# A change to a kernel

A Trainium2 kernel in raw Bass for eight cores. Each change is traced through the code before it is run; then its result is given, and at the end why.

## The inputs

From the reference program:

~~~python
D_MODEL = 2048
BATCH = 4
SEQ = 2048
DEPTH = 1
DEC_BATCH = 128
DEC_SEQ = 8
CHUNK = 128
A_WIDTH = 1024
A_GROUPS = 4
A_GROUP_DIM = A_WIDTH // A_GROUPS
B_WIDTH = 1024
CONV_W = 3
N_MEM = 256
X_HEADS = 4
X_HEAD_DIM = D_MODEL // X_HEADS
D_FF = 4 * D_MODEL
EPS = 1e-6
IN_WIDTHS = (A_WIDTH, A_WIDTH, B_WIDTH, B_WIDTH, B_WIDTH, D_MODEL, D_MODEL)
IN_WIDTH = sum(IN_WIDTHS)
IN_SPLITS = tuple(int(s) for s in np.cumsum(IN_WIDTHS)[:-1])
def setup_inputs(seed: int = 0) -> dict:
    key = jax.random.key(seed)
    ks = jax.random.split(key, 32)
    f32 = jnp.float32
    def nrm(k, shape, scale=1.0):
        return jax.random.normal(k, shape, f32) * scale
    def gain(k, shape):
        return 1.0 + 0.1 * jax.random.normal(k, shape, f32)
    return {
        "x_prompt": nrm(ks[0], (BATCH, SEQ, D_MODEL)),
        "x_sample": nrm(ks[1], (DEC_BATCH, DEC_SEQ, D_MODEL)),
        "state_conv": nrm(ks[2], (DEPTH, DEC_BATCH, CONV_W - 1, B_WIDTH)),
        "cache_mem_k": nrm(ks[3], (DEPTH, DEC_BATCH, N_MEM, X_HEADS, X_HEAD_DIM)),
        "cache_mem_v": nrm(ks[4], (DEPTH, DEC_BATCH, N_MEM, X_HEADS, X_HEAD_DIM)),
        "mem_prompt": nrm(ks[5], (BATCH, N_MEM, D_MODEL)),
        "norm_mix_g": gain(ks[6], (DEPTH, D_MODEL)),
        "w_in": nrm(ks[7], (DEPTH, D_MODEL, IN_WIDTH), D_MODEL ** -0.5),
        "ln_v_g": gain(ks[8], (DEPTH, A_WIDTH)),
        "ln_v_b": nrm(ks[9], (DEPTH, A_WIDTH), 0.02),
        "w_spatial": nrm(ks[10], (DEPTH, A_GROUPS, CHUNK, CHUNK), CHUNK ** -0.5),
        "b_spatial": gain(ks[11], (DEPTH, A_GROUPS, CHUNK)),
        "conv_w": nrm(ks[12], (DEPTH, CONV_W, B_WIDTH), CONV_W ** -0.5),
        "w_branch_a": nrm(ks[13], (DEPTH, A_WIDTH, D_MODEL), A_WIDTH ** -0.5),
        "w_branch_b": nrm(ks[14], (DEPTH, B_WIDTH, D_MODEL), B_WIDTH ** -0.5),
        "w_mix_out": nrm(ks[15], (DEPTH, D_MODEL, D_MODEL), D_MODEL ** -0.5),
        "norm_x_g": gain(ks[16], (DEPTH, D_MODEL)),
        "norm_mem_g": gain(ks[17], (DEPTH, D_MODEL)),
        "w_q": nrm(ks[18], (DEPTH, D_MODEL, D_MODEL), D_MODEL ** -0.5),
        "w_k": nrm(ks[19], (DEPTH, D_MODEL, D_MODEL), D_MODEL ** -0.5),
        "w_v": nrm(ks[20], (DEPTH, D_MODEL, D_MODEL), D_MODEL ** -0.5),
        "w_x_out": nrm(ks[21], (DEPTH, D_MODEL, D_MODEL), D_MODEL ** -0.5),
        "norm_mlp_g": gain(ks[22], (DEPTH, D_MODEL)),
        "w_up": nrm(ks[23], (DEPTH, D_MODEL, D_FF), D_MODEL ** -0.5),
        "w_down": nrm(ks[24], (DEPTH, D_FF, D_MODEL), D_FF ** -0.5),
        "norm_final_g": gain(ks[25], (D_MODEL,)),
    }
~~~

## The kernel

This version passes the check below. Parts that the changes do not touch are left out, as marked.

~~~python
import numpy as np
from contextlib import ExitStack
import concourse.bass as bass
import concourse.mybir as mybir
from concourse.bass_utils import run_bass_kernel_spmd
F32 = mybir.dt.float32
BF16 = mybir.dt.bfloat16
I32 = mybir.dt.int32
AF = mybir.ActivationFunctionType
ALU = mybir.AluOpType
AX = mybir.AxisListType
NCORES = 8
P = 128
D = 2048
KC = 16
NPR = 1024
NSM = 128
TO = NPR + NSM
TX = TO + 2
NT = 3
NW = TO // NT
AW = 1024
EPS = 1e-6
OFF_U, OFF_V, OFF_B, OFF_C, OFF_XIN, OFF_GA, OFF_GB = 0, 1024, 2048, 3072, 4096, 5120, 7168
SCALE = 512 ** -0.5
NB = 3
NKV = 11
SLAB = 4096
BLK = 1024
TH = TO // 2
TQ = TH // 2
PRODS = (2, 5, 1, 4, 3, 7, 6)
KFIRST = 6
V_AFTER = {"cx1": 0, "bu0": 1, "bu1": 2, "bu2": 3, "bu3": 4, "bu4": 5, "bu5": 6, "bu6": 7}
CXBU = ["cx0", "cx1"] + [n for c in range(6) for n in ("bu%d" % c, "cx%d" % (c + 2))] + ["bu6", "bu7"]
def pe_order():
    o = [("x", k) for k in range(KC)]
    for s in range(3):
        for ti in range(9):
            if s or ti >= 7:
                o.append(("v", s, ti))
            if (s, ti) == (1, 3):
                o += [("rb", 0, 0), ("rb", 0, 1)]
            if (s, ti) == (1, 5):
                o.append(("rb", 0, 2))
            if s == 2 and ti < 4:
                o.append(("ms", ti))
            if (s, ti) == (2, 7):
                o.append(("mb",))
    for n in CXBU:
        c = int(n[2])
        o += [("C", c), ("I", c)] if n[:2] == "cx" else [("B", c), ("Z", c), ("U", c)]
        if n in V_AFTER:
            o += [("V", V_AFTER[n], 0), ("V", V_AFTER[n], 1)]
    o += [("K", n) for n in range(2 * KFIRST)]
    for jj in range(8):
        j = 2 * jj
        o += [("gm", h, jj, i) for h in range(2) for i in PRODS]
        if jj < 8 - KFIRST:
            o += [("K", j + 2 * KFIRST), ("K", j + 2 * KFIRST + 1)]
        o += [("BA", j), ("BB", j), ("BA", j + 1), ("BB", j + 1)]
    for k in range(KC):
        o.append(("mix", k))
        if k:
            o.append(("st", 1, k - 1))
    o += [("qs",), ("st", 1, 15), ("qse",)]
    for c in range(4):
        o.append(("q", 0, c))
        o += [("k", 0, b) for b in range((0, 7, 10, 13)[c], (7, 10, 13, 16)[c])]
    o += [("sp", 0, p) for p in range(4)]
    for h in range(1, 4):
        n_vv = (0, 2, 2, 2, 2, 2, 3, 3) if h > 1 else (0, 0, 0, 4, 3, 3, 3, 3)
        o.append(("ss", h - 1))
        for i in range(8):
            o.append(("q" if i % 2 else "qa", h, i // 2))
            if i == 0:
                o.append(("ts", h - 1))
            if h == 1 and i in (1, 2):
                o.append(("tp", 0, i - 1))
            o += [("vv", h - 1, b) for b in range(sum(n_vv[:i]), sum(n_vv[:i + 1]))]
# ... lines 81 to 100 left out
    for fg in range(4):
        if fg:
            o += [("up", fg, j) for j in range(KC)]
        for m in range(8):
            for i in PRODS:
                if i == 6 and fg == 3 and m:
                    o.append(("st3", m - 1))
                o.append(("dm", fg, m, i))
    o += [("st3", 7)] + [("rbf", t) for t in range(NT)]
    return o
def act_order():
# ... lines 112 to 124 left out
    for c in range(8):
        o += [(n, c) for n in ("cs", "t0", "t0s", "pl", "pss")]
        if c:
            o += [("Vb", c - 1, 0), ("Vo", c - 1), ("Vb", c - 1, 1)]
    o += [("Vb", 7, 0), ("Vo", 7), ("Vb", 7, 1)]
    for jj in range(8):
        j = 2 * jj
# ... lines 132 to 152 left out
def dve_order():
    o = [("c", i) for i in range(4)] + [("X", k) for k in range(KC)]
    o += [("rc", 0), ("dg", 0), ("dgh",), ("c", 4), ("c", 5), ("rr",)]
    o += [("mn", q) for q in range(4)] + [("mrc",), ("mdg",)]
    o += [("ln", i) for i in range(9)]
    def tiles(*ts):
        return [(n, t) for t in ts for n in (("lg", "lb") if t < 8 else ("lg", "lf", "lb"))]
    def cx(c):
        return [("t1", c), ("t1h", c)], [(n, c) for n in ("p01", "p2", "ps", "ph", "a1", "a1s", "a2", "a2s", "cr")]
    for n in CXBU:
        c = int(n[2])
        if n[:2] == "cx":
            a, b = cx(c)
            if c == 0:
                o += tiles(0, 1) + a + tiles(2, 3) + b + tiles(4)
            elif c == 1:
                o += a + tiles(5, 6) + b + tiles(7, 8)
            else:
                o += a + b
        else:
            o += [(m, c) for m in ("yb", "z01", "z2", "zr", "zs", "zrs", "ya")]
    todo = [("rp", 0), ("rp", 1), ("rp", 2)] + [("xp2", k) for k in range(KC)]
    todo += [(n, c) for c in range(8) for n in ("x1", "x5", "x2", "x3", "x4")]
    step = -(-len(todo) // (2 * KFIRST - 1))
    for n in range(2 * KFIRST):
        if n:
            o += [("Kb", n - 1), ("Ko", n - 1)]
        o += todo[step * n:step * (n + 1)]
    o += [("Kb", 2 * KFIRST - 1), ("Ko", 2 * KFIRST - 1)] + [(n, 0, 0) for n in ("gwp", "gw1", "gw3", "gw4")]
    for jj in range(8):
        j = 2 * jj
        o += [(n, 0, jj) for n in ("ge5", "gt1", "gt4", "g21")]
        o += [("gwp", 1, jj), ("gw1", 1, jj)]
        o += [(n, 0, jj) for n in ("gt3", "g12", "gt7", "n11")] + [("gw3", 1, jj), ("gw4", 1, jj)]
        o += [(n, 0, jj) for n in ("gt6", "n22")]
        o += [(n, 1, jj) for n in ("ge5", "gt1", "gt4", "g21", "gt3", "g12", "gt7", "n11", "gt6", "n22")]
        if jj < 8 - KFIRST:
            n = j + 2 * KFIRST
            o += [("Kb", n), ("Ko", n), ("Kb", n + 1), ("Ko", n + 1)]
        o += [("ma", j), ("mc", j), ("mm", j), ("ma", j + 1)]
        if jj < 7:
            o += [(n, 0, jj + 1) for n in ("gwp", "gw1", "gw3", "gw4")]
        o += [("mc", j + 1), ("mm", j + 1)]
    o += [("r1", k) for k in range(KC)] + [("rc", 1)]
    o += [("qs",)] + [("q", 0, c) for c in range(4)]
    for p in range(4):
        o += [("mx", 0, p), ("nm", 0, p)]
    for h in range(1, 4):
        o += [("smx", h - 1), ("snm", h - 1)]
        if h == 1:
            o.append(("ri", 0))
        o += [("sri", h - 1), ("spn", h - 1)]
        if h == 1:
            o.append(("pn", 0))
        o += [("q", h, c) for c in range(4)]
        o += [("pvc", h - 1, 1), ("mx", h, 0), ("nm", h, 0), ("pvc", h - 1, 3)]
        for k in range(KC):
# ... lines 210 to 220 left out
    for fg in range(4):
# ... lines 222 to 230 left out
        for m in range(8):
# ... lines 232 to 234 left out
                o += [("wp", fg, m + 1), ("w1", fg, m + 1)]
            o += [("d7", fg, m), ("d6", fg, m)]
            if fg == 3 and m:
                o.append(("ss", m - 1))
    o += [("ss", 7), ("rc", 3)] + [("dgt", t) for t in range(NT)] + [("yt", t) for t in range(NT)]
    o += [("y", k) for k in range(1, KC)]
    return o
def slab_order():
    o = [(("v", s), "w_vx", s, ("v", max(s - 1, 0), 8)) for s in range(4)]
    for n in CXBU:
        c = int(n[2])
        if n[:2] == "cx":
            o.append((("cx", c), "w_cx", c, ("I", c)))
        else:
            o.append((("bu", c), "w_bu", c, ("U", c)))
        if n in V_AFTER:
            s = V_AFTER[n]
            o.append((("V", s), "w_v", s, ("V", s, 1)))
    o += [(("K", s), "w_k", s, ("K", 2 * s + 1)) for s in range(KFIRST)]
    for jj in range(8):
        o += [(("G", h, jj), ("w_ga", "w_gb")[h], jj, ("gm", h, jj, 6)) for h in range(2)]
        if jj < 8 - KFIRST:
            s = jj + KFIRST
            o.append((("K", s), "w_k", s, ("K", 2 * s + 1)))
        o.append((("AB", jj), "w_ab", jj, ("BB", 2 * jj + 1)))
    o += [(("mix", s), "w_mix", s, ("mix", 2 * s + 1)) for s in range(8)]
    o += [(("q", 0, i), "w_q", i, ("q", 0, 2 * i + 1)) for i in range(2)]
    for h in range(1, 4):
        o += [(("q", h, i), "w_q", 2 * h + i, ("q", h, 2 * i + 1)) for i in range(2)]
        o += [(("xo", h - 1, i), "w_xo", 2 * (h - 1) + i, ("xo", h - 1, 8 * i + 7)) for i in range(2)]
    o += [(("xo", 3, i), "w_xo", 6 + i, ("xs", 1)) for i in range(2)]
    for fg in range(4):
        o += [(("up", fg, i), "w_up", 8 * fg + i, ("up", fg, 2 * i + 1)) for i in range(8)]
        o += [(("down", fg, i), "w_down", 8 * fg + i, ("dm", fg, i, 6)) for i in range(8)]
    return o
def set_units():
    o = []
    for u in pe_order():
        n = u[0]
        if n == "C":
            o.append((u, "dve", ("t1h", u[1])))
        elif n == "I":
# ... lines 277 to 279 left out
        elif n == "U":
            o.append((u, "dve", ("ya", u[1])))
        elif n in ("BA", "BB"):
            o.append((u, "dve", ("ma" if n == "BA" else "mc", u[1])))
        elif n == "mix":
            o.append((u, "dve", ("r1", u[1])))
        elif n == "qa" or (n == "q" and u[1] == 0):
            o.append((("q", u[1], u[2]), "dve", ("q", u[1], u[2])))
        elif n == "sp" and u[1] == 0 and u[2] != 2:
            o.append((u, "act", ("ex", 0, 2 * u[2] + 1)))
        elif n == "pv":
# ... lines 291 to 298 left out
def build_program():
    nc = bass.Bass("TRN2", target_bir_lowering=False, dynamic_dma_scratch_size=8192)
    def din(name, shape):
        return nc.dram_tensor(name, list(shape), F32, kind="ExternalInput").ap()
    def dout(name, shape):
        return nc.dram_tensor(name, list(shape), F32, kind="ExternalOutput").ap()
    xT = din("xT", [KC, P, TX])
    sconv = din("sconv", [P, 8, 32])
    ck = din("ck", [4, 16, P, 1024])
    cv = din("cv", [4, 16, P, 1024])
    mem = din("mem", [P, KC, 256])
    W = {n: din(n, [cnt, P, SLAB]) for n, cnt in (
        ("w_vx", 4), ("w_cx", 8), ("w_bu", 8), ("w_ga", 8), ("w_gb", 8), ("w_ab", 8), ("w_k", 8), ("w_v", 8),
        ("w_mix", 8), ("w_q", 8), ("w_xo", 8), ("w_up", 32), ("w_down", 32))}
    gains = din("gains", [P, 5, KC])
# ... lines 314 to 325 left out
    PE = {n: i + 1 for i, n in enumerate(pe_order())}
    ACT = {n: i + 1 for i, n in enumerate(act_order())}
    DVE = {n: i + 1 for i, n in enumerate(dve_order())}
    slabs = slab_order()
    slab_at = {s[0]: i for i, s in enumerate(slabs)}
    first_up = slab_at["up", 0, 0]
    first_gate, first_mix = slab_at["G", 0, 0], slab_at["mix", 0]
    slab_slot = []
    for i in range(len(slabs)):
        if first_gate <= i < first_mix:
            slab_slot.append((first_gate + (i - first_gate) % 2) % NB)
# ... lines 337 to 342 left out
    def slab_in(i):
        return 16 * sum(slab_slot[j] == slab_slot[i] for j in range(2, i + 1))
    def slab_before(i):
        return max(j for j in range(i) if slab_slot[j] == slab_slot[i])
    def v_number(s, ti):
        return ti - 7 if s == 0 else 2 + 9 * (s - 1) + ti
    def v_bank_reader(n):
        if n < 6:
            return ("vs", 0, n)
        m = n - 6
        return ("vs", 0, 7 + m) if m < 2 else ("vs", 1 + (m - 2) // 9, (m - 2) % 9)
# ... lines 354 to 361 left out
    with es:
        def sb(name, shape, dt=F32):
            return es.enter_context(nc.sbuf_tensor(name, list(shape), dt))
        def pst(name, shape, dt=F32):
            return es.enter_context(nc.psum_tensor(name, list(shape), dt))
        BIG = sb("BIG", [P, 16 * TX // 2 + 16 * TO // 2])
        X = BIG[:, 0:8 * TX].bitcast(BF16).rearrange("p (k t) -> p k t", k=KC)
        Y = BIG[:, 8 * TX:8 * TX + 8 * TO].bitcast(BF16).rearrange("p (k t) -> p k t", k=KC)
        R = BIG[:, 0:16 * TO].rearrange("p (k t) -> p k t", k=KC)
# ... lines 371 to 373 left out
        M = Mb.rearrange("p (k t) -> p k t", k=KC)
        H = M
        Q = Mb[:, 0:4 * TO].rearrange("p (c t) -> p c t", c=4)
        O = Mb[:, 4 * TO:8 * TO].rearrange("p (c t) -> p c t", c=4)
        pn = Mb[:, 8 * TO:8 * TO + 2048].rearrange("p (t m) -> p t m", t=8)
        expf = Mr[:, 5632:7680].rearrange("p (t m) -> p t m", t=8)
        PT = Mb[:, 15360:15360 + 2 * TO].rearrange("p (a t) -> p a t", a=2)
# ... lines 381 to 392 left out
        G = Zr[:, 3200:3200 + 4 * TO].rearrange("p (q t) -> p q t", q=4)
        UW = sb("UW", [P, 4096 + 2308 + 1536 + 256])
        Ur = UW[:, 0:4096]
        mst = Ur[:, :].rearrange("p (k m) -> p k m", k=KC)
        KT = Ur[:, 0:2048].bitcast(BF16).rearrange("p (k m) -> p k m", k=KC)
        Vb = Ur[:, 2048:4096].bitcast(BF16).rearrange("p (a d) -> p a d", a=2)
        HS = UW[:, 0:12 * TH].bitcast(BF16).rearrange("p (c q t) -> p c q t", c=8, q=3)
        tu = UW[:, 12 * TH:12 * TH + TO]
        sqsm = Ur[:, 2 * TO:2 * TO + 1024].bitcast(BF16).rearrange("p (k t) -> p k t", k=KC)
        wbuf = sb("wbuf", [P, NB, SLAB], BF16)
        S = UW[:, 4096:6404]
# ... lines 404 to 417 left out
        CA = UW[:, 6404:7940]
# ... lines 419 to 422 left out
        KX = sb("KX", [P, 2048])
        XS = [r[:, TQ * i:TQ * (i + 1)].bitcast(BF16) for r, n in (
# ... lines 425 to 453 left out
        PS = pst("PS", [P, 8, 512])
# ... lines 455 to 460 left out
        def sem(name):
            return es.enter_context(nc.semaphore(name))
        pe_unit, act_op, dve_op = sem("pe_unit"), sem("act_op"), sem("dve_op")
# ... lines 464 to 468 left out
        xs_in = [sem("xs_in%d" % b) for b in range(3)]
        xr_in = [sem("xr_in%d" % k) for k in range(KC)]
        kst_out = sem("kst_out")
        chunkv_out, conv_out, y_out = sem("chunkv_out"), sem("conv_out"), sem("y_out")
        block = es.enter_context(nc.Block())
        def t3(ap):
            return ap.rearrange("p (a t) -> p a t", a=NT)
        def q2(ap):
            return ap.rearrange("p (a t) -> p a t", a=2)
        def twice(ap):
            return ap.unsqueeze(1).to_broadcast([P, 2, 2, TQ])
        def h_of(j):
            return j // 2 + 8 * (j % 2)
        def gbank(h, i):
            b = {2: 0, 4: 0, 6: 0, 5: 2, 3: 2, 1: 4, 7: 4}[i]
            b = b if h == 0 or b == 2 else 4 - b
            return PS[:, b:b + 2, 0:TQ]
        def ghalf(h, nt, half):
            return q2(G[:, 2 * nt + h, half * TH:(half + 1) * TH])
        def vb_of(s, ti):
            return vbank[ti] if s == 0 and ti < 7 else vbank[v_number(s, ti) % 6]
        def v_cols(s):
            return slice(0, 512) if s == 0 else slice(256 + 256 * s, 512 + 256 * s)
        def acc_of(u):
            return acc[set_at[u] % 2]
        def sp_bank(h, p):
            return mb[1][:, :] if h or p == 2 else acc_of(("sp", h, p))[:, 0, :]
        @block.sync
        def _(e):
            e.dma_start(out=gn[:, :, :], in_=gains[:, :, :]).then_inc(gn_in, 16)
            for k in range(KC):
                if k == 3:
                    e.dma_start(out=ident_f[:, :], in_=ident[:, :]).then_inc(ident_in, 16)
                if k >= 3:
                    e.wait_ge(act_op, ACT["sq", 0, k - 3])
                    e.wait_ge(dve_op, DVE["X", k - 3])
                e.dma_start(out=xs[k % 3], in_=xT[k, :, :]).then_inc(xs_in[k % 3], 16)
            e.dma_start(out=mst, in_=mem[:, :, :]).then_inc(mem_in, 16)
            for dst, src in ((cw[:, :, :], cwt[:, :, :]), (sconvT, sconv[:, :, :]),
                             (bspb.rearrange("p g t -> p (g t)").unsqueeze(1), bsp[0:1, :].partition_broadcast(P))):
                e.dma_start(out=dst, in_=src).then_inc(const_in, 16)
            e.dma_start(out=lng.unsqueeze(1), in_=lnv[0:1, :].partition_broadcast(P)).then_inc(lnv_in, 16)
            e.dma_start(out=lnb.unsqueeze(1), in_=lnv[1:2, :].partition_broadcast(P)).then_inc(lnv_in, 16)
            e.wait_ge(dve_op, DVE["lf", 8])
            e.dma_start(out=chunkv_o[:, :], in_=vraw[:, 8, :]).then_inc(chunkv_out, 16)
            for s in range(8):
                e.wait_ge(act_op, ACT["Vo", s])
                e.dma_start(out=mv_o[:, s * 256:(s + 1) * 256], in_=kst).then_inc(kst_out, 16)
            e.wait_ge(act_op, ACT["pss", 7])
            e.dma_start(out=convp_o[:, :, :], in_=pl[:, :, :]).then_inc(conv_out, 16)
            e.dma_start(out=convs_o[:, :, :, :], in_=pss).then_inc(conv_out, 16)
            for m in range(8):
                e.wait_ge(dve_op, DVE["Ko", 2 * m + 1])
                e.dma_start(out=mk_o[:, 2 * m:2 * m + 2, :], in_=kso[:, 2 * m:2 * m + 2, :]).then_inc(kst_out, 16)
            e.wait_ge(pe_unit, PE["gm", 1, 7, 6])
            for k in range(8):
                e.dma_start(out=R[:, k, :], in_=xT[k, :, 0:TO]).then_inc(xr_in[k], 16)
            e.wait_ge(pe_unit, PE["BB", 15])
            for k in range(8, KC):
                e.dma_start(out=R[:, k, :], in_=xT[k, :, 0:TO]).then_inc(xr_in[k], 16)
            for k in range(KC):
                e.wait_ge(dve_op, DVE["y", k] if k else DVE["yt", NT - 1])
                e.dma_start(out=y_o[k, :, :], in_=R[:, k, :]).then_inc(y_out, 16)
            e.wait_ge(y_out, 16 * KC)
            e.wait_ge(conv_out, 32)
            e.wait_ge(chunkv_out, 16)
            e.wait_ge(kst_out, 16 * 16)
        @block.gpsimd
        def _(e):
            for i in range(4):
                if i >= 2:
                    e.wait_ge(dve_op, DVE["X", 3 * i - 5])
                e.dma_start(out=wbuf[:, i // 2, (i % 2) * 2048:(i % 2) * 2048 + 2048],
                            in_=W["w_vx"][i // 2, :, (i % 2) * 2048:(i % 2) * 2048 + 2048]).then_inc(v_in[i], 16)
            e.wait_ge(dve_op, DVE["X", 8])
            loads = []
            for i, (name, w, row, last) in enumerate(slabs):
                if i < 2:
                    continue
                need = PE[slabs[slab_before(i)][3]] if i >= NB else 0
                if first_mix <= i < first_mix + NB and slab_slot[i] == gsum_slot:
                    need = PE["gm", 1, 7, 1]
                loads.append((need, i, "w", i))
            for i, u in enumerate(kv_units):
                need = PE[kv_units[i - NKV]] if i >= NKV else PE["mix", i // 3]
                loads.append((need, PE[u], u[0], i))
            for need, _, what, i in sorted(loads, key=lambda x: (x[0], x[2] != "w", x[1])):
                if need:
                    e.wait_ge(pe_unit, need)
                if what == "w" and i == NB:
                    e.dma_start(out=WsT, in_=wsp[:, :, :, :]).then_inc(wsp_in, 16)
                    e.dma_start(out=triu_b, in_=triu[:, :]).then_inc(wsp_in, 16)
# ... lines 561 to 570 left out
        def _(e):
            def slab(name, nk=KC):
                i = slab_at[name]
                e.wait_ge(w_in[slab_slot[i]], slab_in(i))
                return wbuf[:, slab_slot[i], :].rearrange("p (k n) -> p k n", k=nk)
            def take_set(u):
                n = set_at[u]
                if n >= 2:
                    _, eng, op = sets[n - 2]
                    if eng == "act":
                        e.wait_ge(act_op, ACT[op])
                    else:
                        e.wait_ge(dve_op, DVE[op])
                else:
                    e.wait_ge(act_op, ACT["vs", 2, 8])
                return acc[n % 2]
            def linear(a, wb, col, src, k0=0, ks=range(KC), nk=KC, halo=False):
                for k in ks:
                    for t in range(NT):
                        w = NW + 2 if halo and t == NT - 1 else NW
                        m = e.matmul(a[:, t, 0:w], lhsT=wb[:, k0 + k, col:col + P],
                                     rhs=src[:, k0 + k, t * NW:t * NW + w], start=(k == 0), stop=(k == nk - 1))
                return m
            def stat(bank, k, tiles):
                for t in range(tiles):
                    c0 = t * P if t < 9 else TX - P
                    m = e.matmul(bank[:, t:t + 1], lhsT=sqr[:, k % 2, c0:c0 + P], rhs=ones_b[:, 0:1],
                                 start=(k == 0 and t == 0), stop=(k == KC - 1), skip_group_check=True)
                return m
            for u in pe_order():
# ... lines 601 to 622 left out
                elif kind == "rb":
# ... lines 624 to 626 left out
                    if t == 2:
                        e.wait_ge(act_op, ACT["rbc", n, 0])
                    if n == 0 and t == 0:
                        e.wait_ge(act_op, ACT["vs", 0, 6])
                    m = e.matmul(mb[t % 2][:, 0:NW], lhsT=ones_f[:, :],
                                 rhs=dg[:, 3 * t:3 * t + 3, :].rearrange("p i t -> p (i t)"), start=True, stop=True)
                    if n == 0 and t == 2:
                        m = e.matmul(mb[0][:, NW:NW + 2], lhsT=ones_f[:, :], rhs=dgh, start=True, stop=True)
                    m.then_inc(pe_unit, 1)
                elif kind in ("C", "I"):
                    a = take_set(u)
                    wb = slab(("cx", u[1]))
                    linear(a, wb, 0 if kind == "C" else P, X, halo=True).then_inc(pe_unit, 1)
                elif kind in ("B", "U"):
                    a = take_set(u)
                    wb = slab(("bu", u[1]))
                    if kind == "U":
                        e.matmul(a[:, 0, NW:NW + P], lhsT=Y[:, u[1], NPR:TO], rhs=WsT[:, 1, u[1] // 2, :], start=True,
                                 stop=True)
                    linear(a, wb, 0 if kind == "B" else P, X).then_inc(pe_unit, 1)
                elif kind == "Z":
                    c = u[1]
                    if c == 0:
                        e.wait_ge(dve_op, DVE["lb", 8])
                    e.wait_ge(act_op, ACT["Vb", c, 1])
                    for ti in range(8):
                        m = e.matmul(mb[ti // 4][:, (ti % 4) * P:(ti % 4 + 1) * P], lhsT=Y[:, c, ti * P:(ti + 1) * P],
                                     rhs=WsT[:, 0, c // 2, :], start=True, stop=True)
                    m.then_inc(pe_unit, 1)
                elif kind == "gm":
                    h, jj, i = u[1], u[2], u[3]
                    raw = slab(("G", h, jj), 32)
                    ws = wbuf[:, gsum_slot, :].rearrange("p (k n) -> p k n", k=32)
                    out, first = gbank(h, i), i in (2, 5, 1, 6)
                    prev = (1, jj - 1) if h == 0 else (0, jj)
                    if i == 2:
                        e.wait_ge(dve_op, DVE["gw1", h, jj])
                        wt, rhs = ws[:, 8:16, :], [X[:, c, 0:TH] for c in range(8)]
                        if h:
                            e.wait_ge(dve_op, DVE["gt7", 0, jj])
                        elif jj:
                            e.wait_ge(dve_op, DVE["ma", 2 * jj - 1])
                        else:
                            e.wait_ge(dve_op, DVE["ya", 7])
                            e.wait_ge(dve_op, DVE["xp2", 7])
                    elif i == 5:
                        wt, rhs = ws[:, 0:8, :], [X[:, 8 + c, TH:TO] for c in range(8)]
# ... lines 674 to 677 left out
                        else:
                            e.wait_ge(dve_op, DVE["xp2", 15])
                    elif i == 1:
                        wt, rhs = ws[:, 16:24, :], [XS[3 * c + 2] for c in range(8)]
# ... lines 682 to 685 left out
                    elif i == 4:
                        wt, rhs = raw[:, 8:16, :], [X[:, 8 + c, 0:TH] for c in range(8)]
                        e.wait_ge(act_op, ACT["ge2", h, jj])
                        if h == 0 and jj == 0:
                            e.wait_ge(dve_op, DVE["x4", 7])
                    elif i == 3:
                        wt, rhs = raw[:, 0:8, :], [X[:, c, TH:TO] for c in range(8)]
                        e.wait_ge(dve_op, DVE["ge5", h, jj])
                    elif i == 7:
                        wt, rhs = raw[:, 16:24, :], [XS[3 * c + 1] for c in range(8)]
                        e.wait_ge(dve_op, DVE["gt1", h, jj])
                        e.wait_ge(dve_op, DVE["gw3", h, jj])
                    else:
                        wt, rhs = raw[:, 24:32, :], [XS[3 * c] for c in range(8)]
                        e.wait_ge(dve_op, DVE["g21", h, jj])
                        e.wait_ge(dve_op, DVE["gw4", h, jj])
                    for c in range(8):
                        for hf in range(2):
                            mm = e.matmul(out[:, hf, :], lhsT=wt[:, c, :], rhs=rhs[c][:, hf * TQ:(hf + 1) * TQ],
                                          start=(first and c == 0), stop=(c == 7), skip_group_check=True)
                    mm.then_inc(pe_unit, 1)
                elif kind in ("BA", "BB"):
                    jj = u[1] // 2
                    if u[1] % 2 == 0:
# ... lines 710 to 712 left out
                    if u == ("BA", 0):
                        e.wait_ge(dve_op, DVE["ya", 7])
                    linear(a, wb, (u[1] % 2) * P, Y, 0 if kind == "BA" else 8, range(8), 8).then_inc(pe_unit, 1)
                elif kind == "ms":
                    q = u[1]
                    e.wait_ge(act_op, ACT["msq", q])
                    if q == 0:
                        e.wait_ge(act_op, ACT["rbc", 0, 1])
                    for kk in range(4):
                        for mt in range(2):
                            m = e.matmul(mb[1][:, mt:mt + 1], lhsT=msq[:, q % 2, kk, mt * P:(mt + 1) * P],
                                         rhs=ones_b[:, 0:1], start=(q == 0 and kk == 0 and mt == 0),
                                         stop=(q == 3 and kk == 3), skip_group_check=True)
                    m.then_inc(pe_unit, 1)
                elif kind == "mb":
                    e.wait_ge(dve_op, DVE["mdg",])
                    e.wait_ge(act_op, ACT["rbc", 0, 2])
                    e.matmul(mb[0][:, 0:256], lhsT=ones_f[:, :], rhs=mdg.rearrange("p i m -> p (i m)"), start=True,
                             stop=True).then_inc(pe_unit, 1)
                elif kind == "K":
                    n = u[1]
                    wb = slab(("K", n // 2))
                    if n < 2:
                        e.wait_ge(dve_op, DVE["z2", 7])
                        e.wait_ge(act_op, ACT["Vb", 7, 1])
                    if n >= 2:
                        e.wait_ge(dve_op, DVE["Ko", n - 2])
                    for k in range(KC):
                        m = e.matmul(mb[n % 2][:, 0:256], lhsT=wb[:, k, (n % 2) * P:(n % 2 + 1) * P], rhs=mnT[:, k, :],
                                     start=(k == 0), stop=(k == KC - 1))
                    m.then_inc(pe_unit, 1)
                elif kind == "V":
                    s, mt = u[1], u[2]
                    wb = slab(("V", s))
                    if s:
                        e.wait_ge(dve_op, DVE["z01" if mt == 0 else "z2", s - 1])
                    else:
                        e.wait_ge(act_op, ACT["mbc",])
                        e.wait_ge(dve_op, DVE["mn", 3])
                    for k in range(KC):
                        m = e.matmul(mb[mt][:, 0:256], lhsT=mnT[:, k, mt * P:(mt + 1) * P], rhs=wb[:, k, :],
                                     start=(k == 0), stop=(k == KC - 1))
                    m.then_inc(pe_unit, 1)
                elif kind == "mix":
                    k = u[1]
                    a = take_set(u)
                    wb = slab(("mix", k // 2))
                    if k == 0:
                        e.wait_ge(dve_op, DVE["mm", 13])
# ... lines 762 to 766 left out
                elif kind == "st":
                    n, k = u[1], u[2]
                    e.wait_ge(act_op, ACT["sq", n, k])
                    if n == 1 and k == 0:
                        e.wait_ge(dve_op, DVE["Ko", 15])
                    if n == 2 and k == 0:
                        e.wait_ge(act_op, ACT["tsc", 3])
                    stat(mb[0] if n == 2 else mb[1], k, 8 if n == 2 else 9).then_inc(pe_unit, 1)
                elif kind in ("qs", "qse"):
                    ws = [slab(("q", 0, i)) for i in range(2)]
                    e.wait_ge(act_op, ACT["xn", 1, 14 if kind == "qs" else 15])
                    for k in (range(15) if kind == "qs" else range(15, KC)):
                        for c in range(4):
                            m = e.matmul(mb[0][:, c * P:(c + 1) * P], lhsT=ws[c // 2][:, k, (c % 2) * P:(c % 2 + 1) * P],
                                         rhs=X2[:, k, NPR:TO], start=(k == 0 and c == 0), stop=(k == KC - 1),
                                         skip_group_check=True)
                    m.then_inc(pe_unit, 1)
                elif kind == "q" and u[1] == 0:
                    c = u[2]
                    a = take_set(u)
# ... lines 787 to 867 left out
                elif kind == "pv":
# ... lines 869 to 872 left out
                    for hf in range(2):
                        for mt in range(2):
                            m = e.matmul(a[:, hf, :], lhsT=Vb[:, mt, (4 * h + c) * P:(4 * h + c + 1) * P],
                                         rhs=PT[:, mt, hf * 512:(hf + 1) * 512], start=(mt == 0), stop=(mt == 1))
                    m.then_inc(pe_unit, 1)
# ... lines 878 to 1004 left out
        def _(e):
            for u in act_order():
# ... lines 1007 to 1042 left out
                elif kind == "vc":
                    s, ti = u[1], u[2]
                    e.wait_ge(pe_unit, PE["x", 15] if s == 0 and ti < 7 else PE["v", s, ti])
                    n = 256 if s else 512
                    e.activation(out=vraw[:, ti, v_cols(s)], in_=vb_of(s, ti)[:, 0:n], func=AF.Copy,
# ... lines 1048 to 1168 left out
        def _(e):
            for u in dve_order():
# ... lines 1171 to 1288 left out
                    e.tensor_tensor(out=pbuf[:, 2 + 2 * NW:2 + NPR], in0=acc_of(("I", c))[:, 2, 0:NPR - 2 * NW],
                                    in1=t1[:, 2 * NW:NPR], op=ALU.mult).then_inc(dve_op, 1)
# ... lines 1291 to 1298 left out
                    e.tensor_tensor(out=pbuf[:, 0:2], in0=acc_of(("I", c))[:, 2, NW:NW + 2], in1=t1[:, TO:TX],
                                    op=ALU.mult).then_inc(dve_op, 1)
# ... lines 1301 to 1326 left out
                elif kind == "z01":
                    c = u[1]
                    e.wait_ge(pe_unit, PE["Z", c])
                    if c:
                        e.wait_ge(dve_op, DVE["ya", c - 1])
                    e.tensor_tensor(out=tz[:, 0:4 * P].rearrange("p (i t) -> p i t", i=4),
                                    in0=mb[0][:, :].rearrange("p (i t) -> p i t", i=4),
                                    in1=bspb[:, c // 2, :].unsqueeze(1).to_broadcast([P, 4, P]),
                                    op=ALU.add).then_inc(dve_op, 1)
                elif kind == "z2":
                    c = u[1]
                    e.tensor_tensor(out=tz[:, 4 * P:8 * P].rearrange("p (i t) -> p i t", i=4),
# ... lines 1339 to 1341 left out
                elif kind == "zr":
                    e.wait_ge(dve_op, DVE["z2", u[1]])
                    e.tensor_tensor(out=tz[:, 0:NPR], in0=tz[:, 0:NPR], in1=rbc[:, 0:NPR], op=ALU.mult).then_inc(
                        dve_op, 1)
# ... lines 1346 to 1352 left out
                elif kind == "zrs":
                    e.wait_ge(dve_op, DVE["zs", u[1]])
                    e.tensor_tensor(out=tz[:, NPR:TO], in0=tz[:, NPR:TO], in1=rbc[:, NPR:TO], op=ALU.mult).then_inc(
                        dve_op, 1)
                elif kind == "ya":
                    c = u[1]
                    e.wait_ge(dve_op, DVE["zrs", c])
                    e.tensor_tensor(out=t3(Y[:, c, :]), in0=acc_of(("U", c))[:, :, 0:NW], in1=t3(tz),
                                    op=ALU.mult).then_inc(dve_op, 1)
                elif kind == "mn":
                    q = u[1]
                    e.wait_ge(mem_in, 16)
                    e.tensor_tensor(out=mnT[:, 4 * q:4 * q + 4, :], in0=mst[:, 4 * q:4 * q + 4, :],
                                    in1=gn[:, 4, 4 * q:4 * q + 4].unsqueeze(2).to_broadcast([P, 4, 256]),
                                    op=ALU.mult).then_inc(dve_op, 1)
                elif kind == "rp":
                    if u[1] == 0:
                        e.wait_ge(chunkv_out, 16)
                        e.wait_ge(dve_op, DVE["ya", 7])
                        e.tensor_scalar(out=rp32.bitcast(I32), in0=rbc[:, 0:TO].bitcast(I32), scalar1=0x7F800000,
                                        scalar2=None, op0=ALU.bitwise_and).then_inc(dve_op, 1)
                    elif u[1] == 1:
                        e.wait_ge(dve_op, DVE["rp", 0])
                        e.tensor_copy(out=rpb, in_=rp32).then_inc(dve_op, 1)
                    else:
                        e.tensor_scalar(out=rbc[:, 0:TO].bitcast(I32), in0=rbc[:, 0:TO].bitcast(I32), scalar1=0x007FFFFF,
                                        scalar2=0x3F800000, op0=ALU.bitwise_and, op1=ALU.bitwise_or).then_inc(dve_op, 1)
                elif kind == "xp2":
                    k = u[1]
                    e.wait_ge(dve_op, DVE["rp", 1])
                    e.wait_ge(pe_unit, PE["U", 7])
                    e.tensor_tensor(out=X[:, k, 0:TO], in0=X[:, k, 0:TO], in1=rpb, op=ALU.mult).then_inc(dve_op, 1)
                elif kind in ("x1", "x2", "x3", "x4", "x5"):
                    c = u[1]
                    lo, hi = X[:, c, 0:TO], X[:, 8 + c, 0:TO]
                    if kind == "x1":
                        e.wait_ge(dve_op, DVE["xp2", 8 + c])
                        if c == 0:
                            e.wait_ge(act_op, ACT["pss", 7])
                        e.tensor_tensor(out=XS[3 * c], in0=lo[:, 0:TH], in1=lo[:, TH:TO], op=ALU.add).then_inc(dve_op, 1)
                    elif kind == "x5":
                        e.tensor_tensor(out=XS[3 * c + 1], in0=hi[:, 0:TH], in1=hi[:, TH:TO], op=ALU.add).then_inc(dve_op, 1)
                    elif kind == "x2":
                        e.tensor_tensor(out=XS[3 * c + 2], in0=lo[:, 0:TH], in1=hi[:, TH:TO], op=ALU.add).then_inc(dve_op, 1)
# ... lines 1397 to 1400 left out
                    else:
                        e.tensor_tensor(out=hi[:, 0:TH], in0=hi[:, 0:TH], in1=lo[:, 0:TH], op=ALU.subtract).then_inc(
                            dve_op, 1)
                elif kind in ("gwp", "gw1", "gw3", "gw4"):
                    h, jj = u[1], u[2]
                    i = slab_at["G", h, jj]
                    raw, ws = wbuf[:, slab_slot[i], :], wbuf[:, gsum_slot, :]
                    if kind == "gwp":
                        e.wait_ge(w_in[slab_slot[i]], slab_in(i))
                        if h or jj:
# ... lines 1411 to 1413 left out
                        e.tensor_tensor(out=ws[:, 0:2 * BLK], in0=raw[:, 0:2 * BLK], in1=raw[:, 2 * BLK:4 * BLK],
                                        op=ALU.add).then_inc(dve_op, 1)
                    elif kind == "gw1":
                        if h or jj:
                            e.wait_ge(pe_unit, PE["gm", 0, jj, 1] if h else PE["gm", 1, jj - 1, 1])
                        e.tensor_tensor(out=ws[:, 2 * BLK:3 * BLK], in0=raw[:, 0:BLK], in1=raw[:, BLK:2 * BLK],
                                        op=ALU.add).then_inc(dve_op, 1)
                    else:
                        x, y = (2, 1) if kind == "gw3" else (3, 0)
                        e.wait_ge(dve_op, DVE["gw1", h, jj])
                        e.tensor_tensor(out=raw[:, x * BLK:(x + 1) * BLK], in0=raw[:, x * BLK:(x + 1) * BLK],
                                        in1=raw[:, y * BLK:(y + 1) * BLK], op=ALU.subtract).then_inc(dve_op, 1)
# ... lines 1426 to 1441 left out
                elif kind in ("g21", "g12"):
                    h, jj = u[1], u[2]
                    nt, half = (1, 0) if kind == "g21" else (0, 1)
                    e.wait_ge(dve_op, DVE["rp", 2])
                    e.tensor_tensor(out=ghalf(h, nt, half), in0=gbank(h, 4 if nt else 3),
                                    in1=q2(rbc[:, half * TH:(half + 1) * TH]), op=ALU.mult).then_inc(dve_op, 1)
# ... lines 1448 to 1459 left out
                elif kind in ("ma", "mc"):
                    j, h = u[1], (0 if kind == "ma" else 1)
                    q = 2 * (j % 2) + h
                    src = ("BA" if h == 0 else "BB", j)
                    e.wait_ge(pe_unit, PE[src])
                    e.wait_ge(act_op, ACT["sg", j, h])
# ... lines 1466 to 1479 left out
                elif kind == "mdg":
                    e.wait_ge(dve_op, DVE["mrc",])
                    e.wait_ge(pe_unit, PE["rb", 0, 2])
                    e.tensor_tensor(out=mdg, in0=ident_f[:, :].unsqueeze(1).to_broadcast([P, 2, P]),
                                    in1=mrt.unsqueeze(2).to_broadcast([P, 2, P]), op=ALU.mult).then_inc(dve_op, 1)
                elif kind == "Kb":
                    n = u[1]
                    e.wait_ge(pe_unit, PE["K", n])
                    e.tensor_tensor(out=KT[:, n, :], in0=mb[n % 2][:, 0:256], in1=rbm, op=ALU.mult).then_inc(dve_op, 1)
                elif kind == "Ko":
                    n = u[1]
                    if n == 0:
# ... lines 1492 to 1494 left out
                elif kind in ("r1", "xo"):
                    k = u[-1]
                    src = ("mix", k) if kind == "r1" else u
                    if kind == "r1":
                        e.wait_ge(xr_in[k], 16)
                    e.wait_ge(pe_unit, PE[src])
                    e.tensor_tensor(out=t3(R[:, k, :]), in0=acc_of(src)[:, :, 0:NW], in1=t3(R[:, k, :]),
                                    op=ALU.add).then_inc(dve_op, 1)
                elif kind == "qs":
                    e.wait_ge(pe_unit, PE["qse",])
                    e.tensor_copy(out=Q[:, :, NPR:TO], in_=mb[0][:, :].rearrange("p (c t) -> p c t", c=4)).then_inc(
                        dve_op, 1)
                elif kind == "q" and u[1] == 0:
                    c = u[2]
                    e.wait_ge(pe_unit, PE[u])
# ... lines 1510 to 1669 left out
_CACHE = {}
def _program():
    if "nc" not in _CACHE:
        _CACHE["nc"] = build_program()
    return _CACHE["nc"]
def _slabs(w, ncol=256):
    rows, cols = w.shape
    return np.ascontiguousarray(w.reshape(rows // P, P, cols // ncol, ncol).transpose(2, 1, 0, 3)).reshape(
        cols // ncol, P, -1)
def _make_in_maps(x_prompt, x_sample, state_conv, cache_mem_k, cache_mem_v, mem_prompt,
# ... lines 1680 to 1683 left out
    A = lambda a: np.ascontiguousarray(np.asarray(a, dtype=f))
    x_prompt, x_sample = A(x_prompt), A(x_sample)
    state_conv, cache_mem_k, cache_mem_v, mem_prompt = A(state_conv), A(cache_mem_k), A(cache_mem_v), A(mem_prompt)
    def fm(gv):
        return np.asarray(gv, dtype=f).reshape(KC, P).T
# ... lines 1689 to 1701 left out
    def cols(off, n=AW):
        return wi[:, off:off + n].reshape(D, n // P, P)
    def pair(a, b):
        return np.concatenate([a, b], axis=2).reshape(D, -1)
# ... lines 1706 to 1710 left out
    def blocks(w):
        b = w.reshape(2, 8, P, 8, 2, P)
        b = np.stack([b[k, :, :, :, n] for n, k in ((0, 0), (1, 1), (0, 1), (1, 0))], axis=0)
        return np.ascontiguousarray(b.transpose(3, 2, 0, 1, 4)).reshape(8, P, SLAB)
# ... lines 1715 to 1720 left out
        w_k=_slabs(A(w_k[0])), w_v=_slabs(A(w_v[0])), w_mix=_slabs(A(w_mix_out[0])), w_q=_slabs(A(w_q[0])),
# ... lines 1722 to 1767 left out
def kernel(**inputs):
    in_maps = _make_in_maps(**inputs)
    nc = _program()
    res = run_bass_kernel_spmd(nc, in_maps, core_ids=list(range(NCORES)))
    return _assemble(res.results)
~~~

## The check

Each version is built for the chip and then run in the instruction-level simulator with its race detector on. The run must end, and the outputs must be finite and agree with the reference within bounds. A version can fail by a data race, a semaphore race, a deadlock, NaN or inf, wrong values, a read of memory that it has not written, or a refusal by the build. The simulator fills memory that was never written with NaN and refuses most reads of bytes that still belong to an earlier tile.

## Change 1, to the kernel above

~~~diff
--- before.py
+++ after.py
@@ -30,7 +30,7 @@
 TH = TO // 2
 TQ = TH // 2
 PRODS = (2, 5, 1, 4, 3, 7, 6)
-KFIRST = 6
+K_AFTER = {"cx4": 0, "cx6": 1}
 V_AFTER = {"cx1": 0, "bu0": 1, "bu1": 2, "bu2": 3, "bu3": 4, "bu4": 5, "bu5": 6, "bu6": 7}
 CXBU = ["cx0", "cx1"] + [n for c in range(6) for n in ("bu%d" % c, "cx%d" % (c + 2))] + ["bu6", "bu7"]
 def pe_order():
@@ -52,12 +52,12 @@
         o += [("C", c), ("I", c)] if n[:2] == "cx" else [("B", c), ("Z", c), ("U", c)]
         if n in V_AFTER:
             o += [("V", V_AFTER[n], 0), ("V", V_AFTER[n], 1)]
-    o += [("K", n) for n in range(2 * KFIRST)]
+        if n in K_AFTER:
+            o += [("K", 2 * K_AFTER[n]), ("K", 2 * K_AFTER[n] + 1)]
+    o += [("K", n) for n in range(2 * len(K_AFTER), 16)]
     for jj in range(8):
         j = 2 * jj
         o += [("gm", h, jj, i) for h in range(2) for i in PRODS]
-        if jj < 8 - KFIRST:
-            o += [("K", j + 2 * KFIRST), ("K", j + 2 * KFIRST + 1)]
         o += [("BA", j), ("BB", j), ("BA", j + 1), ("BB", j + 1)]
     for k in range(KC):
         o.append(("mix", k))
@@ -171,14 +171,19 @@
                 o += a + b
         else:
             o += [(m, c) for m in ("yb", "z01", "z2", "zr", "zs", "zrs", "ya")]
-    todo = [("rp", 0), ("rp", 1), ("rp", 2)] + [("xp2", k) for k in range(KC)]
+            if c == 5:
+                o += [("rp", 0), ("rp", 1)]
+        if n in K_AFTER:
+            o += [(m, 2 * K_AFTER[n] + d) for d in range(2) for m in ("Kb", "Ko")]
+    todo = [("xp2", k) for k in range(KC)]
     todo += [(n, c) for c in range(8) for n in ("x1", "x5", "x2", "x3", "x4")]
-    step = -(-len(todo) // (2 * KFIRST - 1))
-    for n in range(2 * KFIRST):
-        if n:
+    first = 2 * len(K_AFTER)
+    step = -(-len(todo) // (16 - first - 1))
+    for n in range(first, 16):
+        if n > first:
             o += [("Kb", n - 1), ("Ko", n - 1)]
-        o += todo[step * n:step * (n + 1)]
-    o += [("Kb", 2 * KFIRST - 1), ("Ko", 2 * KFIRST - 1)] + [(n, 0, 0) for n in ("gwp", "gw1", "gw3", "gw4")]
+        o += todo[step * (n - first):step * (n - first + 1)]
+    o += [("Kb", 15), ("Ko", 15)] + [(n, 0, 0) for n in ("gwp", "gw1", "gw3", "gw4")] + [("rp", 2)]
     for jj in range(8):
         j = 2 * jj
         o += [(n, 0, jj) for n in ("ge5", "gt1", "gt4", "g21")]
@@ -186,9 +191,6 @@
         o += [(n, 0, jj) for n in ("gt3", "g12", "gt7", "n11")] + [("gw3", 1, jj), ("gw4", 1, jj)]
         o += [(n, 0, jj) for n in ("gt6", "n22")]
         o += [(n, 1, jj) for n in ("ge5", "gt1", "gt4", "g21", "gt3", "g12", "gt7", "n11", "gt6", "n22")]
-        if jj < 8 - KFIRST:
-            n = j + 2 * KFIRST
-            o += [("Kb", n), ("Ko", n), ("Kb", n + 1), ("Ko", n + 1)]
         o += [("ma", j), ("mc", j), ("mm", j), ("ma", j + 1)]
         if jj < 7:
             o += [(n, 0, jj + 1) for n in ("gwp", "gw1", "gw3", "gw4")]
@@ -250,12 +252,11 @@
         if n in V_AFTER:
             s = V_AFTER[n]
             o.append((("V", s), "w_v", s, ("V", s, 1)))
-    o += [(("K", s), "w_k", s, ("K", 2 * s + 1)) for s in range(KFIRST)]
+        if n in K_AFTER:
+            o.append((("K", K_AFTER[n]), "w_k", K_AFTER[n], ("K", 2 * K_AFTER[n] + 1)))
+    o += [(("K", s), "w_k", s, ("K", 2 * s + 1)) for s in range(len(K_AFTER), 8)]
     for jj in range(8):
         o += [(("G", h, jj), ("w_ga", "w_gb")[h], jj, ("gm", h, jj, 6)) for h in range(2)]
-        if jj < 8 - KFIRST:
-            s = jj + KFIRST
-            o.append((("K", s), "w_k", s, ("K", 2 * s + 1)))
         o.append((("AB", jj), "w_ab", jj, ("BB", 2 * jj + 1)))
     o += [(("mix", s), "w_mix", s, ("mix", 2 * s + 1)) for s in range(8)]
     o += [(("q", 0, i), "w_q", i, ("q", 0, 2 * i + 1)) for i in range(2)]
@@ -521,10 +522,9 @@
                 e.wait_ge(dve_op, DVE["Ko", 2 * m + 1])
                 e.dma_start(out=mk_o[:, 2 * m:2 * m + 2, :], in_=kso[:, 2 * m:2 * m + 2, :]).then_inc(kst_out, 16)
             e.wait_ge(pe_unit, PE["gm", 1, 7, 6])
-            for k in range(8):
-                e.dma_start(out=R[:, k, :], in_=xT[k, :, 0:TO]).then_inc(xr_in[k], 16)
-            e.wait_ge(pe_unit, PE["BB", 15])
-            for k in range(8, KC):
+            for k in range(KC):
+                if k >= 4:
+                    e.wait_ge(pe_unit, PE["mix", k - 4])
                 e.dma_start(out=R[:, k, :], in_=xT[k, :, 0:TO]).then_inc(xr_in[k], 16)
             for k in range(KC):
                 e.wait_ge(dve_op, DVE["y", k] if k else DVE["yt", NT - 1])
@@ -649,6 +649,8 @@
                     if c == 0:
                         e.wait_ge(dve_op, DVE["lb", 8])
                     e.wait_ge(act_op, ACT["Vb", c, 1])
+                    if "cx%d" % (c + 1) in K_AFTER:
+                        e.wait_ge(dve_op, DVE["Ko", 2 * K_AFTER["cx%d" % (c + 1)] + 1])
                     for ti in range(8):
                         m = e.matmul(mb[ti // 4][:, (ti % 4) * P:(ti % 4 + 1) * P], lhsT=Y[:, c, ti * P:(ti + 1) * P],
                                      rhs=WsT[:, 0, c // 2, :], start=True, stop=True)
@@ -732,9 +734,10 @@
                 elif kind == "K":
                     n = u[1]
                     wb = slab(("K", n // 2))
-                    if n < 2:
-                        e.wait_ge(dve_op, DVE["z2", 7])
-                        e.wait_ge(act_op, ACT["Vb", 7, 1])
+                    if n % 2 == 0 and n <= 2 * len(K_AFTER):
+                        c, v = {0: (2, 3), 1: (4, 5)}.get(n // 2, (7, 7))
+                        e.wait_ge(dve_op, DVE["z2", c])
+                        e.wait_ge(act_op, ACT["Vb", v, 1])
                     if n >= 2:
                         e.wait_ge(dve_op, DVE["Ko", n - 2])
                     for k in range(KC):
@@ -1368,13 +1371,13 @@
                 elif kind == "rp":
                     if u[1] == 0:
                         e.wait_ge(chunkv_out, 16)
-                        e.wait_ge(dve_op, DVE["ya", 7])
                         e.tensor_scalar(out=rp32.bitcast(I32), in0=rbc[:, 0:TO].bitcast(I32), scalar1=0x7F800000,
                                         scalar2=None, op0=ALU.bitwise_and).then_inc(dve_op, 1)
                     elif u[1] == 1:
                         e.wait_ge(dve_op, DVE["rp", 0])
                         e.tensor_copy(out=rpb, in_=rp32).then_inc(dve_op, 1)
                     else:
+                        e.wait_ge(dve_op, DVE["ya", 7])
                         e.tensor_scalar(out=rbc[:, 0:TO].bitcast(I32), in0=rbc[:, 0:TO].bitcast(I32), scalar1=0x007FFFFF,
                                         scalar2=0x3F800000, op0=ALU.bitwise_and, op1=ALU.bitwise_or).then_inc(dve_op, 1)
                 elif kind == "xp2":
~~~

### Trace

1. The hunks in order.
 - `KFIRST` becomes `K_AFTER = {"cx4": 0, "cx6": 1}`.
 - `pe_order`: K0,K1 follow cx4, K2,K3 follow cx6, K4..K15 come after CXBU, and none remain in the gate loop. Banks `mb[0]`, `mb[1]`.
 - `dve_order`: `rp` 0,1 move to just after `ya` 5, the matching `Kb`/`Ko` follow cx4 and cx6, the todo list is re-chunked, and `rp` 2 goes after `gwp..gw4`.
 - The gate loop loses its `Kb`/`Ko`.
 - `slab_order`: the K slabs move the same way, which touches `slab_slot` and `w_in`.
 - sync: the R loads for k>=4 wait `mix k-4`; the `BB 15` wait goes.
 - `Z`: a new wait on `Ko`.
 - `K`: new waits on `z2` and `Vb`.
 - `rp`: the `ya 7` wait moves from rp 0 to rp 2.

2. K order and banks. CXBU runs cx0 cx1 bu0 cx2 bu1 cx3 bu2 cx4 bu3 cx5 bu4 cx6 bu5 cx7 bu6 bu7. Around cx4 the PE runs B2 Z2 U2 V3, C4 I4 K0 K1, B3 Z3 U3 V4. Does K0 overwrite a live bank? The last users of `mb` are Z2 (read by z01 2, z2 2) and V3 (read on ACT by Vb 3). For n=0, `(2, 3)` gives waits on `z2 2` and `Vb 3,1`. z01 2 precedes z2 2 on DVE, and `Vo 3` stands between the two Vb in the ACT list; `act_op` and `dve_op` counts include all earlier operations. K1 inherits both waits from the in-order PE stream.

3. Middle and last K. n=2: `(4, 5)`; before it Z4 and V5 used `mb`, so z2 4 and Vb 5,1 are the right pair, plus `Ko 0`. n=3: `Ko 1`. n=4: `n <= 4` holds and n//2=2 gives the default (7,7), matching Z7 and V7 (after bu6; Z7 is in bu7). n=5 waits `Ko 3`; n=15 waits `Ko 13`. Every K has its bank guard.

4. Who writes `mb` next after K1? Z3, for which "cx4" is in K_AFTER, so it waits `Ko 1`. After K3 comes Z5, with "cx6", waiting `Ko 3`. Kb and Ko of the even unit are earlier in the count. V4 follows Z3 and waits `z01 3`. So no PE write meets a DVE read on one bank, which the Trainium skill's PSUM page makes an error.

5. Could these waits form a cycle? K0 needs Vb 3,1, which ACT reaches after `cs 4 .. pss 4`. Those are fed by C4, I4 and the cx4 DVE operations, all ahead of K0 and Kb 0 in their queues (the ACT bodies are left out). K2 needs Vb 5,1, after ACT's c=6, again behind cx6. V5 is issued in bu4, earlier. Z3 needs Ko 1, which in DVE order stands just before bu3's `yb`. Kb 0 needs only PE K0. There is no backward edge.

6. Operands of the early K. mnT is complete: V0 waited `mn 3` on the same PE. `rbm` for Kb: V0 also waited `mbc`. Kb writes KT at `Ur[:, 0:2048]`, over mst; mst's readers are `mn` (DVE, earlier) and `msq` on ACT, which precedes mbc through the `ms` units. The places of kso, tz, rp32 and rpb, and the three lines under Ko's `if n == 0`, are left out, so aliasing there cannot be checked.

7. Slabs. Before the gates stand 4+8+8+8+8=36 slabs, against 34 before. `first_gate`=36 gives gate slots 0 and 1, alternating; formerly 1 and 2. The third slot, presumably `gsum_slot`, is 2 (its definition is left out). Does the first `gwp` overwrite a slab still being read? If the earlier slots go i%3, slab 35 (K7) is in slot 2; its last reader is PE K15. DVE's `Kb 15` waits `PE["K", 15]` and stands before `gwp 0,0`. That closes it. Slab order matches PE order: V then K within each n, and K slabs 2..7 at the end. `first_mix` = 36+24 = 60, as before (34+26). The gate loop now takes three slabs per jj over two slots, with needs from `slab_before`, so the parity change is computed.

8. The todo list: 16+40=56 items, first=4, step=ceil(56/11)=6. n=4 takes 0..5, n=13 takes 54..55, n=14 and n=15 nothing. All are issued, and Kb/Ko 4..15 each appear once, Ko 15 last.

9. rp. rp 0 only reads rbc (into rp32), rp 1 writes rpb; neither changes what `zr 6`, `zr 7` read. rp 2 overwrites rbc and now waits `ya 7`; zr and zrs of 7 precede that. Its consumers g21 and g12 wait `rp 2`, which is issued before them. Does x1 lose its cover of ya 7, formerly given by rp 0? x1 waits `xp2 8+c`, whose count exceeds ya 7's. xp2 itself waits `rp 1` and PE U 7, after the last PE reader of X through those units; its writes touch X alone. A same-engine read after write needs a semaphore by the Trainium skill's VectorE page, and rp 1 and xp2 carry theirs.

10. What else did `ya 7` at rp 0 protect? If rp32 or rpb shared bytes with scratch of cx7, bu6 or bu7, the early move would break it, as rpb lives from bu5 to xp2 15. Likewise, rp32 now comes after Ko 0..3, whose rows leave by DMA only after `pss 7`. The allocation lines are left out; nothing printed shows an overlap. The chunkv_out wait, kept, points to rp32 or rpb using vraw bytes, freed after lb 8. This stays open as a risk.

11. R loads. R row k spans words 1152k..1152k+1151; X ends at 9232, Y starts there. k=0..7 ends at 9216, inside X, whose last PE reader is gm 1,7,6, awaited before. Row 8 first reaches Y; it waits `mix 4`, later on PE than `BB 15`. Rows 4..7 wait more than before. Does r1 stall? r1 k needs load k, which needs mix k-4; mix k needs r1 k-2 for its set, which needs mix k-6; st 1,k-1 needs r1 k-1, which needs mix k-5. Each points backward. Row 15 waits mix 11. No loop.

12. kst_out: mk_o stores still follow all eight mv_o stores on sync, so Vo's kst handling sees no new early increments; the total is 16 stores, 16*16. mk_o 7 waits Ko 15, now earlier than the gates, so sync reaches the R loads no later.

13. Weighing. Every printed bank, slot and order change carries its guard. The riskiest new access is K0's write of `mb[0]` between V3 and Z3, closed by `z2 2`, `Vb 3,1` before and `Ko 1` after. The remaining doubt is hidden aliasing of rp32, rpb and kso. The forecast is a pass.

Verdict before the run: it passes the check (chance of passing: 73 in 100).

### Result

The version passed the check. It also gave the right result on a Trainium2 chip.

## Why change 1 passed

A near version failed with a data race:

~~~text
PsumBankConflict: PSUM bank conflict (core 0): Activation READ(PS) and the earlier PE WRITE(PS) both use PSUM bank 6, partitions 0-31, and nothing orders them: the earlier instruction is PE instruction #1568 and engine Activation is only synchronized with PE instructions through #1552.
Prior Instruction I-2467 :  PE Matmult out=[dt.float32@PS_set+3072:[[4096, 128], [1, 256]]] in=[dt.bfloat16@Z_set+3840:[[18432, 128], [1, 256]], dt.bfloat16@wbuf_set+7936:[[12288, 128], [1, 128]]] start_tensor_calc=False stop_tensor_calc=True tile_size=(128, 128) tile_position=(0, 0)  update:S[pe_unit]++1
[cut]
~~~

From that version to this one:

~~~diff
--- before.py
+++ after.py
@@ -736,5 +736,5 @@
                     wb = slab(("K", n // 2))
                     if n % 2 == 0 and n <= 2 * len(K_AFTER):
-                        c, v = {0: (2, 2), 1: (4, 4)}.get(n // 2, (7, 7))
+                        c, v = {0: (2, 3), 1: (4, 5)}.get(n // 2, (7, 7))
                         e.wait_ge(dve_op, DVE["z2", c])
                         e.wait_ge(act_op, ACT["Vb", v, 1])
~~~

The delicate place is where K0 and K1 take over the two banks `mb[0]`, `mb[1]` in the middle of CXBU. Just before it, PE issues Z2, U2, V3, C4, I4. Activation may still be reading those banks, through `Vb` of unit 3. DVE is done with them: the two halves of V3 themselves waited for `z01` 2 and `z2` 2 before they wrote. K0 then writes `mb[0]` with `start=(k == 0)`. The line `{0: (2, 3), 1: (4, 5)}` makes it wait for `z2 2` and `Vb 3,1`; K2 likewise waits for `z2 4` and `Vb 5,1`.

The near version waited for `Vb` 2 and 4, one V unit too early, although `V_AFTER` puts V3 after bu2 and V5 after bu4. Its K matmuls could therefore write a bank while ACT still had to read V3 or V5 from it. The message fits: an Activation read of bank 6 against an earlier PE write of shape `[1, 256]`, ACT synchronized with PE only through #1552 and the write being #1568. The write reads `wbuf` 128 wide and its other operand 256 wide, which is a K matmul; V reads `wbuf` 256 wide. The `wbuf` offset 7936 is 4096 + 15*256, the last k of the first column half, so it is an even K, on `mb[0]`. Sixteen instructions is that unit's k loop, so #1552 is the last matmul of the I unit before it, which fits ACT standing at `Vb` after `pss`. If the slots go `i%3` (those lines are left out), K0's slab 16 is in slot 1 and K2's slab 23 in slot 2, and the pair is V3's `Vb` against K0.

The rule comes from the message and the Trainium skill's PSUM page: two engines on one bank and quadrant must be ordered. Afterwards `Ko` 1 and 3 hold back Z3 and Z5.

The trace in hindsight. Steps 2 and 3 decided it: they paired K0 with V3 and K2 with V5, the indices the near version had wrong.

Step 11 has one false detail: the last PE reader of X is gm 1,7,3, since gm 7 and gm 6 read XS. It does no harm, because the awaited gm 1,7,6 comes later on PE. No other printed claim is false. Recounted: 36 slabs before the gates against 34, `first_mix` 60, 56 todo items in steps of 6, row 8 starting at word 9216 with X ending at 9232.

Step 7's `i%3` slots and third gate slot, the ACT bodies in step 5, and the aliasing in steps 6 and 10 rested on left-out lines. The pass, and the right result on the chip, settle the doubt about `rp32`, `rpb` and `kso` for this version.

To carry over. When a unit is moved between others that share its PSUM banks, list the last reader of each bank on every engine at the new place, and check that each wait names that unit's index rather than its neighbour's.
